# A change to a kernel

A Trainium2 kernel in raw Bass for eight cores. Each change is traced through the code before it is run; then its result is given, and at the end why.

## The inputs

From the reference program:

~~~python
D_MODEL = 1024
BATCH = 1
SEQ = 1024
DEPTH = 1
CHUNK = 64
MIX_WIDTH = D_MODEL
HG_HEADS = 4
HG_DK = 128
HG_DV = 128
HG_WIDTH = HG_HEADS * HG_DV
SW_HEADS = 8
SW_KV_HEADS = 2
SW_GROUP = SW_HEADS // SW_KV_HEADS
SW_HEAD_DIM = 64
SW_WIDTH = SW_HEADS * SW_HEAD_DIM
SW_WINDOW = 128
SW_WIN_CHUNKS = SW_WINDOW // CHUNK
IN_SIZES = (HG_HEADS * HG_DK, HG_HEADS * HG_DK, HG_WIDTH, HG_WIDTH,
            SW_WIDTH, SW_KV_HEADS * SW_HEAD_DIM, SW_KV_HEADS * SW_HEAD_DIM)
IN_OFFS = tuple(int(v) for v in np.cumsum((0,) + IN_SIZES))
IN_COLS = IN_OFFS[-1]
PEER_HEADS = 8
PEER_NKEYS = 128
PEER_NEXP = PEER_NKEYS * PEER_NKEYS
PEER_DKEY = 256
PEER_HALF = PEER_DKEY // 2
PEER_TOPK = 16
PEER_BLOCK = 128
RMS_EPS = 1e-6
kernel_name = "hymba_hgrn2_swa_peer_block"
_drawn_inputs = setup_inputs
def setup_inputs(seed: int = 0) -> dict:
    key = jax.random.key(seed)
    ks = jax.random.split(key, 13)
    f32 = jnp.float32
    nrm = lambda k, shp, sc: jax.random.normal(k, shp, f32) * sc
    return {
        "x": nrm(ks[0], (BATCH, SEQ, D_MODEL), 1.0),
        "norm1_g": 1.0 + nrm(ks[1], (DEPTH, D_MODEL), 0.02),
        "w_in": nrm(ks[2], (DEPTH, D_MODEL, IN_COLS), D_MODEL ** -0.5),
        "hg_lb_logits": nrm(ks[3], (DEPTH + 1, HG_HEADS * HG_DK), 1.0),
        "hg_norm_g": 1.0 + nrm(ks[4], (DEPTH, HG_WIDTH), 0.02),
        "sw_sinks": nrm(ks[5], (DEPTH, SW_HEADS), 0.5),
        "w_out": nrm(ks[6], (DEPTH, MIX_WIDTH, D_MODEL), MIX_WIDTH ** -0.5),
        "norm2_g": 1.0 + nrm(ks[7], (DEPTH, D_MODEL), 0.02),
        "peer_wq": nrm(ks[8], (DEPTH, D_MODEL, PEER_HEADS * PEER_DKEY), D_MODEL ** -0.5),
        "peer_subkeys": nrm(ks[9], (DEPTH, PEER_HEADS, 2, PEER_NKEYS, PEER_HALF), PEER_HALF ** -0.5),
        "peer_u": nrm(ks[10], (DEPTH, PEER_NEXP, D_MODEL), D_MODEL ** -0.5),
        "peer_v": nrm(ks[11], (DEPTH, PEER_NEXP, D_MODEL), PEER_HEADS ** -0.5),
        "final_norm_g": 1.0 + nrm(ks[12], (D_MODEL,), 0.02),
    }
def setup_inputs(seed=0):
    import zlib
    import numpy as np
    out = dict(_drawn_inputs(seed))
    spreads = {}
    factors = {'hg_norm_g': 9.397, 'sw_sinks': 24.164, 'final_norm_g': 24.101, 'norm2_g': 11.208}
    for name, (base, spread) in spreads.items():
        noise = np.random.default_rng([zlib.crc32(name.encode()), seed]).standard_normal(out[name].shape)
        drawn = base * np.exp(spread * noise) if base else spread * noise
        out[name] = __import__('jax').numpy.asarray(drawn.astype(out[name].dtype))
    for name, factor in factors.items():
        out[name] = (out[name] * factor).astype(out[name].dtype)
    return out
~~~

## The kernel

This version passes the check below. Parts that the changes do not touch are left out, as marked.

~~~python
from contextlib import ExitStack
import numpy as np
import concourse.bass as bass
from concourse import mybir
P = 128
F32 = mybir.dt.float32
U32 = mybir.dt.uint32
ALU = mybir.AluOpType
ACT = mybir.ActivationFunctionType
AX_X = mybir.AxisListType.X
NCORES = 8
D = 1024
SEQ = 1024
DC = D // P
HC = DC // 2
HG = 4
HW = HG * P
SW_HEADS, SW_KV, HD, T = 8, 2, 64, 64
GROUP = SW_HEADS // SW_KV
KV = 2 * SW_KV * HD
LEVELS = 6
PH, NKEYS, TOPK = 8, 128, 16
NHK = PH * TOPK
UNITS = PH // 2
# ... lines 25 to 29 left out
NEG = -3.0e38
SCRATCH = 4096
# ... lines 32 to 42 stand in the diff
def batch_of(column):
    return next(n for n, cols in enumerate(BATCHES) if column < cols.stop)
def is_own(n):
    return n % 4 == 0
def shape_constants():
# ... lines 48 to 54 left out
    for n in range(LEVELS):
# ... lines 56 to 58 left out
        to = u[:, None]
# ... lines 60 to 107 left out
def build(nc, a):
    with ExitStack() as ctx:
        def sb(name, shape, dt=F32):
            return ctx.enter_context(nc.sbuf_tensor(name, shape, dt))
# ... lines 112 to 118 left out
        tiny, unit, undo = sb("tiny", [P, 1]), sb("unit", [P, 1]), sb("undo", [P, 1])
        esink = sb("esink", [P, GROUP])
        stat, own_root = sb("stat", [P, 4, BLOCKS]), sb("own_root", [P, 2])
        lb2 = sb("lb2", [P, 2, HW])
        wzi = sb("wzi", [P, 2, DC, HW])
# ... lines 124 to 132 stand in the diff
        ke = pick[:, 0:LEVELS]
        attn = sb("attn", [P, HG, T])
        qT, kT, qb = sb("qT", [P, HG, T]), sb("kT", [P, HG, T]), sb("qb", [P, HG, T])
        state, btot = sb("state", [P, HG, P]), sb("btot", [P, HG])
        swq, kvn = sb("swq", [P, 2 * P]), sb("kvn", [P, 2, P])
# ... lines 138 to 144 stand in the diff
        qn, qnT = sb("qn", [P, 2, P]), sb("qnT", [P, 2, P])
        ss = sb("ss", [P, 2, 2, NKEYS])
        skT = sb("skT", [P, 2, 4, NKEYS])
        h2_a = sb("h2", [P, D])
# ... lines 149 to 160 left out
        sumsq, xstat = sb("sumsq", [P, 4]), sb("xstat", [P, 4, 4])
        chunk = DC * HW
# ... lines 163 to 175 stand in the diff
        e_silu, r_silu = oS, swT[:].rearrange("p i t -> p (i t)")
        onehot = rest[:].rearrange("p n (k m) -> p n k m", k=TOPK)
        xs = [xs_a[:], rz[:]]
        h2 = [h2_a[:], x2[0].rearrange("p c t -> p (c t)")]
        gf = ez[:]
        def bank(n, k=1, parts=None):
# ... lines 182 to 193 stand in the diff
        nat_in = [sem(f"nat_in{n}") for n in range(BLOCKS)]
        wq_in, sk_in = ([sem(f"{name}{n}") for n in range(PH)] for name in ("wq_in", "sk_in"))
        uv_in = [sem(f"uv_in{n}") for n in range(RING)]
        S = {n: sem(n) for n in ("tab lbsm lbps lb xe dup dup_sb raw lexp ss ms rs ready xg xp z cap ex f logf suf esuf acc kd i vp stp part qg e_silu x_silu silu "
# ... lines 198 to 203 left out
        def _(sp):
            def load(to, src, done):
                sp.dma_start(to, src).then_inc(done, 16)
# ... lines 207 to 213 left out
            def x_block(n):
                load(x2[XBUF[n]], a["xT"][ORDER[n]], x_in[n])
            def squares_input(k):
                load(natural[k], a["x"][ORDER[k]], nat_in[k])
# ... lines 218 to 224 stand in the diff
            squares_input(0)
            x_block(1)
# ... lines 227 to 235 left out
            load(w_swkv, a["w_swkv"], L["swkv_in"])
            for k in range(2, BLOCKS):
                squares_input(k)
            sp.wait_ge(S["i"], 2)
# ... lines 240 to 246 stand in the diff
            load(wout[:], a["w_out"], L["wout_in"])
# ... lines 248 to 257 stand in the diff
            load(st[:], a["alibi"][1], L["alibi_in"])
            sp.wait_ge(S["s_ps"], 1)
            keys_in(2)
# ... lines 261 to 273 stand in the diff
            sp.wait_ge(S["i"], BLOCKS)
            queries_in(6)
            sp.wait_ge(S["q_ps"], 5)
            queries_in(7)
            sp.wait_ge(S["s_ps"], 5)
            keys_in(6)
            sp.wait_ge(S["s_ps"], 6)
            keys_in(7)
            for g in range(2):
                sp.wait_ge(S["fin"], 1 + g)
                sp.dma_start(a["out"][g * T:(g + 1) * T, 0:HW], xs[g][0:T, :]).then_inc(L["out_sem"], 16)
            sp.wait_ge(L["out_sem"], 64)
        @block.gpsimd
        def _(pool):
            def scale_x(n):
                pool.wait_ge(x_in[n], 16)
                x = x2[XBUF[n]]
                nc.gpsimd.tensor_tensor(x, x, g1c.unsqueeze(2).broadcast_to([P, DC, P]), ALU.mult).then_inc(S["xp"], 1)
            def gather(s):
# ... lines 293 to 301 stand in the diff
            pool.wait_ge(x_in[0], 16)
# ... lines 303 to 309 stand in the diff
                    pool.wait_ge(S["rows"], 1)
                elif s == 1:
                    pool.wait_ge(S["rows"], 2)
                elif s == TOPK // 2:
                    pool.wait_ge(S["rows"], 3)
# ... lines 315 to 322 stand in the diff
            v = nc.vector
            lb, neg_omlb = lb2[:, 0, :], lb2[:, 1, :]
            def scale_x(n):
                dve.wait_ge(x_in[n], 16)
                for half in range(2):
                    cs = slice(half * HC, (half + 1) * HC)
                    x = x2[XBUF[n]][:, cs]
                    v.tensor_tensor(x, x, g1c[:, cs].unsqueeze(2).broadcast_to([P, HC, P]), ALU.mult).then_inc(S["xg"], 1)
            def inverse_norms(b):
# ... lines 332 to 338 left out
            def cap(n):
                dve.wait_ge(S["z"], n + 1)
                v.tensor_scalar(ez[:], z_bank(n), stat[:, 2, n:n + 1], ARG_CAP, ALU.mult, ALU.min).then_inc(S["cap"], 1)
            def keys_and_forget(n):
# ... lines 343 to 354 left out
            def decayed_keys(n):
                dve.wait_ge(S["esuf"], n + 1)
                to = kdo if is_own(n) else kd
                v.tensor_tensor(to[:], to[:], kk[:], ALU.mult).then_inc(S["kd"], 1)
# ... lines 359 to 374 left out
            def window_scores(g):
# ... lines 376 to 384 left out
            def window_probs(g):
                dve.wait_ge(S["p"], g + 1)
                s.step(v.reduce_sum(ssum[:, 0, :], st[:], AX_X))
                s.step(v.tensor_tensor(ssum[:, 0, :], ssum[:, 0, :], esink[:], ALU.add))
                s.step(v.reciprocal(ssum[:, 1, :], ssum[:, 0, :]))
                v.tensor_tensor(st[:], st[:], ssum[:, 1, :].unsqueeze(2).broadcast_to([P, GROUP, P]), ALU.mult).then_inc(S["pn"], 1)
            def decayed(g, h):
                n = HG * g + h
                dve.wait_ge(S["E"], n + 1)
                if h == 0:
                    dve.wait_ge(S["qT"], g + 1)
                    dve.wait_ge(S["kT"], g + 1)
# ... lines 397 to 403 left out
            def weights(g, h):
                n = HG * g + h
                dve.wait_ge(S["hs"], n + 1)
                scores = ps[OWN, B_LS[g], 0:(LEVELS + 1) * T].rearrange("p (n t) -> p n t", n=LEVELS + 1)
                s.step(v.tensor_tensor(pick[OWN], scores, level[OWN], ALU.mult))
                v.reduce_sum(attn[OWN, h, :], pick[OWN].rearrange("p n t -> p t n"), AX_X).then_inc(S["at"], 1)
# ... lines 410 to 429 left out
            def turned_x(g):
                dve.wait_ge(S["XT"], g + 1)
                if g > 0:
                    dve.wait_ge(S["q_ps"], UNITS)
# ... lines 434 to 439 left out
            def inverse_norm(k, where):
                mean, root, tmp = (xstat[:, m, k:k + 1] for m in range(3))
# ... lines 442 to 450 left out
            def grown_state(g):
# ... lines 452 to 455 left out
                for h in range(HG):
                    done = v.scalar_tensor_tensor(state[:, h, :], state[:, h, :], btot[:, h:h + 1],
# ... lines 458 to 521 left out
            def choose(k, n):
# ... lines 523 to 555 left out
            def slot(n):
                g = n // (NHK // 2)
                dve.wait_ge(uv_in[n % RING], 16 * (n // RING) + 16)
                if n % (NHK // 2) == 0:
                    dve.wait_ge(S["h2"], 2 * (g + 1))
                v.scalar_tensor_tensor(u[n % RING], u[n % RING], 1.0, h2[g], ALU.mult, ALU.mult,
                                       accum_out=dots[:, n:n + 1]).then_inc(S["dot"], 1)
            def chosen(k, lo, hi):
                for step in range(lo, hi):
                    choose(k, step)
            def slots(lo, hi):
                for n in range(lo, hi):
                    slot(n)
# ... lines 569 to 586 left out
            keys_and_forget(0)
            inverse_norms(1)
            cap(1)
# ... lines 590 to 600 stand in the diff
            keys_and_forget(2)
            window_probs(0)
            cap(3)
            weights(0, 0)
# ... lines 605 to 629 left out
            chosen(1, 0, 3)
            slot(1)
            chosen(1, 3, 6)
# ... lines 633 to 718 stand in the diff
            slot(50)
            first_x(1)
# ... lines 721 to 758 left out
        def _(act):
            s = Steps(act, act_steps)
            f = nc.scalar.activation
            copy = nc.scalar.copy
            def squares(k):
                act.wait_ge(nat_in[k], 16)
                f(natural[k], natural[k], ACT.Square, accum_out=stat[:, 0, k:k + 1]).then_inc(S["ss"], 1)
            def root(b):
                cols = BATCHES[b]
                act.wait_ge(S["ms"], b + 1)
                s.step(f(stat[:, 2, cols], stat[:, 1, cols], ACT.Ln))
                f(stat[:, 2, cols], stat[:, 2, cols], ACT.Exp, scale=-0.5).then_inc(S["rs"], 1)
            def exps(n):
                act.wait_ge(S["cap"], n + 1)
                s.step(f(ez[:], ez[:], ACT.Exp))
                s.step(f(rz[:], ez[:], ACT.Ln, bias=unit[:], scale=LN_SCALE))
                f(rz[:], rz[:], ACT.Exp, bias=undo[:], scale=-1.0).then_inc(S["ex"], 1)
# ... lines 776 to 780 left out
            def decay_suffix(n):
                act.wait_ge(S["suf"], n + 1)
                if n % 4 > 1:
                    act.wait_ge(S["stp"], n)
                elif n == 4:
                    act.wait_ge(S["kdv"], 1)
                f((kdo if is_own(n) else kd)[:], bank(B_SUF), ACT.Exp).then_inc(S["esuf"], 1)
            def values(n):
# ... lines 789 to 794 left out
                f((vo if is_own(n) else vp)[:], bank(B_I), ACT.Copy, scale=stat[:, 2, n:n + 1]).then_inc(S["vp"], 1)
            def own_roots(g):
                act.wait_ge(S["dup"], g + 1)
                copy(own_root[:, g:g + 1], bank(B_DUP[g])[:, 0:1]).then_inc(S["dup_sb"], 1)
# ... lines 799 to 807 stand in the diff
                    done = copy(lb2[:, k], bank(B_LB + k))
                done.then_inc(S["lb"], 1)
            def part_scaled(g):
                act.wait_ge(S["part"], g + 1)
                act.wait_ge(S["dup_sb"], g + 1)
                if g > 0:
                    act.wait_ge(S["on"], g)
                    act.wait_ge(S["raw"], 1)
                f(qg[:], raw_parts if g > 0 else bank(B_PART[g]), ACT.Copy, scale=own_root[:, g:g + 1]).then_inc(S["qg"], 1)
            def exps_silu(g):
                act.wait_ge(S["e_silu"], g + 1)
                s.step(f(e_silu, e_silu, ACT.Exp))
                s.step(f(r_silu, e_silu, ACT.Ln, bias=unit[:], scale=LN_SCALE))
                f(r_silu, r_silu, ACT.Exp, bias=undo[:], scale=-1.0).then_inc(S["x_silu"], 1)
            def window_scaled(g):
# ... lines 823 to 833 stand in the diff
            def keys_turned(g):
                act.wait_ge(S["KT"], g + 1)
                copy(kT[:], bank(B_KT[g])[:, 0:HG * T].rearrange("p (h t) -> p h t", h=HG)).then_inc(S["kT"], 1)
            def window_turned(g):
                act.wait_ge(S["TR"], g + 1)
                act.wait_ge(S["silu"], g + 1)
                copy(swT[:], bank(B_TR[g], 1, 4)).then_inc(S["swT"], 1)
# ... lines 841 to 844 left out
            def probs_turned(g):
                act.wait_ge(S["PT"], g + 1)
                copy(pT[:], bank(B_PT[g], 1, GROUP)).then_inc(S["pT"], 1)
            def window_mixed(g):
# ... lines 849 to 855 stand in the diff
                if n > 0:
                    act.wait_ge(S["hs"], n)
                f(dec[:].rearrange("p n t -> p (n t)"), bank(B_D[g])[:, 0:(LEVELS + 1) * T], ACT.Exp).then_inc(S["E"], 1)
# ... lines 859 to 862 left out
            def output_root():
                act.wait_ge(S["oms"], 1)
                s.step(f(ostat[OWN, 1, :], ostat[OWN, 0, :], ACT.Ln))
                f(ostat[OWN, 1, :], ostat[OWN, 1, :], ACT.Exp, scale=-0.5).then_inc(S["ors"], 1)
# ... lines 867 to 873 left out
            def x_root(k):
                act.wait_ge(S["xms"], k + 1)
                s.step(f(xstat[:, 1, k:k + 1], xstat[:, 0, k:k + 1], ACT.Ln))
                f(xstat[:, 1, k:k + 1], xstat[:, 1, k:k + 1], ACT.Exp, scale=-0.5).then_inc(S["xrs"], 1)
            def peer_queries(k):
                act.wait_ge(S["q_ps"], k + 1)
                if k > 0:
                    act.wait_ge(S["qT_ps"], k)
                copy(qn[:].rearrange("p n d -> p (n d)"), bank(B_Q)[:, 0:2 * P]).then_inc(S["qn"], 1)
            def peer_turned(k):
                act.wait_ge(S["qT_ps"], k + 1)
                if k > 0:
                    act.wait_ge(S["s_ps"], k)
                copy(qnT[:].rearrange("p n d -> p (n d)"), bank(B_Q)[:, 2 * P:4 * P]).then_inc(S["qnT"], 1)
            def peer_scores(k):
                act.wait_ge(S["s_ps"], k + 1)
                act.wait_ge(S["xroot"], k // UNITS + 1)
                if k > 1:
                    act.wait_ge(S["sx"], k - 1)
                f(ss[:, k % 2].rearrange("p n d -> p (n d)"), bank(B_S)[:, 0:2 * P], ACT.Copy,
                  scale=xstat[:, 1, k // UNITS:k // UNITS + 1]).then_inc(S["ss_sb"], 1)
            def normed_rows(g):
                act.wait_ge(S["H2"], g + 1)
                act.wait_ge(S["xroot"], g + 1)
                for half in range(2):
                    f(h2[g][:, half * HW:(half + 1) * HW], bank(B_H2[g] + half), ACT.Copy, scale=xstat[:, 1, g:g + 1]).then_inc(S["h2"], 1)
            def gate_exps(k):
                act.wait_ge(S["sx"], k + 1)
                f(gates[:, k, :], gates[:, k, :], ACT.Exp).then_inc(S["gx"], 1)
            def slot(n):
# ... lines 904 to 911 left out
                f(diag[:, n % DIAGS], pair[:, 0:T], ACT.Copy, scale=wts[:, n % DIAGS:n % DIAGS + 1]).then_inc(S["diag"], 1)
            def second_half_out(g):
                act.wait_ge(S["fin"], g + 1)
                act.dma_start(a["out"][g * T:(g + 1) * T, HW:D], xs[g][T:, :]).then_inc(L["out_sem"], 16)
            def exps_and_logs():
                nc.scalar.preload_act_table_set("natural_log_exp_and_others")
            def slots(lo, hi):
                for n in range(lo, hi):
                    slot(n)
# ... lines 921 to 926 left out
            f(lb2[0:1], lb2[0:1], ACT.Exp).then_inc(S["lexp"], 1)
# ... lines 928 to 935 stand in the diff
            exps(1)
            keys_turned(0)
# ... lines 938 to 957 stand in the diff
            window_exps(0)
            log_forget(2)
            probs_turned(0)
            exps(3)
# ... lines 962 to 968 left out
            decay_suffix(3)
            level_decays(0, 3)
            values(3)
            own_roots(1)
# ... lines 973 to 979 stand in the diff
            peer_queries(0)
            peer_turned(0)
            peer_scores(0)
            exps(4)
            peer_queries(1)
            queries_turned(1)
# ... lines 986 to 1056 stand in the diff
            slots(51, 53)
            peer_queries(4)
# ... lines 1059 to 1093 left out
        def _(pe):
            mm, tr = nc.tensor.matmul, nc.tensor.transpose
# ... lines 1096 to 1099 left out
                    pe.wait_ge(S["xp"], n)
# ... lines 1101 to 1108 stand in the diff
                    done = mm(z_bank(n), x2[XBUF[n]][:, c, :], wzi[:, 0, c, :], start=(c == 0), stop=(c == DC - 1))
                if hi == DC:
                    done.then_inc(S["z"], 1)
            def values(n, lo=0, hi=DC):
# ... lines 1113 to 1118 stand in the diff
                    done = mm(bank(B_I), x2[XBUF[n]][:, c, :], wzi[:, 1, c, :], start=(c == 0), stop=(c == DC - 1))
                if hi == DC:
                    done.then_inc(S["i"], 1)
            def suffix(n):
# ... lines 1123 to 1139 left out
            def state_step(n):
                pe.wait_ge(S["kd"], n + 1)
                pe.wait_ge(S["vp"], n + 1)
                if n == 4:
                    pe.wait_ge(S["state"], 2)
                    pe.wait_ge(S["mixsw"], 2)
# ... lines 1146 to 1156 left out
            def total_decays():
                pe.wait_ge(S["acc"], 5)
                pe.wait_ge(S["qnT"], UNITS)
# ... lines 1160 to 1162 left out
            def keys_turned(g):
# ... lines 1164 to 1171 left out
            def queries_turned(g):
# ... lines 1173 to 1175 left out
                else:
                    pe.wait_ge(S["raw"], 1)
# ... lines 1178 to 1180 left out
            def queries_and_gate(g, lo=0, hi=DC):
                if g == 0:
                    pe.wait_ge(S["cap"], 2)
# ... lines 1184 to 1194 left out
            def window_projected(g):
                if g == 0:
                    pe.wait_ge(L["swq_in"], 16)
# ... lines 1198 to 1205 stand in the diff
                        mm(to[kv * T:(kv + 1) * T, 0:KV], x[:, c, T:], w_swq[:, c, kv * KV:(kv + 1) * KV], start=(c == 0), stop=(c == DC - 1))
                for c in range(DC):
                    done = mm(to[:, KV:2 * KV], x[:, c, :], w_swkv[:, c, :], start=(c == 0), stop=(c == DC - 1))
                done.then_inc(S["swkv"], 1)
# ... lines 1210 to 1216 stand in the diff
                for n in range(2):
                    tr(to[:, n, :], swq[:, n * P:(n + 1) * P], ident[:])
                tr(to[:, 2, :], kvn[:, 0, :], ident[:])
                mm(to[0:T, 3, :], kvn[:, 0, T:], ident[:], start=True, stop=True)
                mm(to[T:, 3, :], kvn[:, 0, 0:T], ident[:], start=True, stop=True).then_inc(S["TR"], 1)
            def window_scores(g):
# ... lines 1223 to 1227 left out
                for n in range(2):
                    for odd in range(2):
                        rows_of = slice(odd * T, (odd + 1) * T)
                        for kv in range(SW_KV):
                            ts = slice(kv * T, (kv + 1) * T)
# ... lines 1233 to 1235 left out
            def probs_turned(g):
                pe.wait_ge(S["pn"], g + 1)
                for i in range(GROUP):
                    done = tr(bank(B_PT[g], 1, GROUP)[:, i, :], st[:, i, :], ident[:])
                done.then_inc(S["PT"], 1)
            def window_outputs(g):
# ... lines 1242 to 1248 left out
                done.then_inc(S["OT"], 1)
            def level_sums(g, h):
                n = HG * g + h
                if h == 0:
                    pe.wait_ge(S["logf"], 4 * g + 1)
                    pe.wait_ge(S["qT"], g + 1)
                    pe.wait_ge(S["kT"], g + 1)
# ... lines 1256 to 1259 left out
                mm(bank(B_D[g])[:, 0:(LEVELS + 1) * T], ffo[OWN, h * P:(h + 1) * P], sums[OWN], start=True, stop=True).then_inc(S["Dp"], 1)
            def level_scores(g, h):
# ... lines 1262 to 1269 left out
                mm(ps[OWN, B_LS[g], LEVELS * T:(LEVELS + 1) * T], kT[:, h, :], qT[:, h, :], start=True, stop=True).then_inc(S["hs"], 1)
# ... lines 1271 to 1283 left out
            def outputs_turned(g):
                pe.wait_ge(S["on"], g + 1)
                pe.wait_ge(S["E"], HG * (g + 1))
                if g > 0:
                    pe.wait_ge(S["vp"], BLOCKS)
# ... lines 1289 to 1291 left out
            def mixed_out(g, part, mix):
                if part == 1:
                    pe.wait_ge(S["mixsw"], g + 1)
                    if g == 0:
                        pe.wait_ge(L["wout_in"], 16)
                    else:
                        pe.wait_ge(S["cap"], BLOCKS)
# ... lines 1299 to 1312 left out
            def halves_summed(k, where):
# ... lines 1314 to 1322 stand in the diff
                for cc in range(HC):
                    if k % UNITS == 0 and cc == HC // 2:
                        pe.wait_ge(S["hT"], 2 * (k // UNITS) + 2)
# ... lines 1326 to 1330 left out
                done.then_inc(S["q_ps"], 1)
            def peer_turned(k):
                pe.wait_ge(S["qn"], k + 1)
                for n in range(2):
                    done = tr(bank(B_Q)[:, (2 + n) * P:(3 + n) * P], qn[:, n, :], ident[:])
                done.then_inc(S["qT_ps"], 1)
            def peer_scores(k):
# ... lines 1338 to 1348 stand in the diff
                pe.wait_ge(S["esuf"], 4 * (g + 1))
# ... lines 1350 to 1355 left out
            def slot(n):
                g, m = divmod(n, NHK // 2)
                pe.wait_ge(S["diag"], n + 1)
                for half in range(2):
                    done = mm(bank(B_ACC[g])[half * T:(half + 1) * T], diag[:, n % DIAGS], vr[n % RING][:, half * HW:(half + 1) * HW],
                              start=(m == 0), stop=(m == NHK // 2 - 1))
                done.then_inc(S["vd"], 1)
            def slots(lo, hi):
                for n in range(lo, hi):
                    slot(n)
# ... lines 1366 to 1376 left out
            def own_roots(g):
                pe.wait_ge(L["tables_in"], 32)
                pe.wait_ge(S["ready"], len(BATCHES) if g > 0 else 1)
# ... lines 1380 to 1387 stand in the diff
            keys_turned(0)
            suffix(0)
# ... lines 1390 to 1392 left out
            state_step(0)
            suffix(1)
# ... lines 1395 to 1401 stand in the diff
            level_sums(0, 0)
            window_scores(0)
            forgets(3)
# ... lines 1405 to 1434 left out
            peer_turned(0)
            peer_scores(0)
            peer_queries(1)
# ... lines 1438 to 1546 stand in the diff
            slot(47)
            mixed_out(1, 1, mix_sw)
# ... lines 1549 to 1585 left out
def lay_out(inputs):
# ... lines 1587 to 1599 left out
    small = [arr(g)[0].reshape(DC, P).T for g in ("norm1_g", "norm2_g")] + [arr("hg_norm_g")[0].reshape(HG, P).T]
# ... lines 1601 to 1627 left out
~~~

## The check

Each version is built for the chip and then run in the instruction-level simulator with its race detector on. The run must end, and the outputs must be finite and agree with the reference within bounds. A version can fail by a data race, a semaphore race, a deadlock, NaN or inf, wrong values, a read of memory that it has not written, or a refusal by the build. The simulator fills memory that was never written with NaN and refuses most reads of bytes that still belong to an earlier tile.

## Change 1, to the kernel above

~~~diff
--- before.py
+++ after.py
@@ -32,11 +32,10 @@
 RING = 7
 DIAGS = 8
 ORDER = [3, 2, 1, 0, 7, 6, 5, 4]
-XBUF = [0, 1, 1, 0, 1, 0, 1, 0]
+XBUF = [0, 1, 1, 0, 1, 0, 2, 1]
 BLOCKS = len(ORDER)
 BATCHES = [slice(0, 1), slice(1, 2), slice(2, 4), slice(4, 8)]
-QUARTER = [0, 1, 2, 3, 3, 0, 1, 2]
-KEYS_AT = [0, 1, 0, 1, 1, 0, 1, 0]
+QUARTER = [0, 1, 2, 3, 2, 3, 0, 1]
 SMALL = 2 * DC + HG + GROUP + TOPK
 PARTS = {"q": (0, HW), "z": (HW, HW), "i": (2 * HW, HW), "gate": (3 * HW, HW),
          "swq": (4 * HW, SW_HEADS * HD), "swkv": (4 * HW + SW_HEADS * HD, KV)}
@@ -124,9 +123,9 @@
         pool_mem = sb("pool", [P, 3 * DC * HW + DC * KV])
         wout = sb("wout", [P, DC, D])
         wq_a_mem = sb("wq_a", [P, DC * HW])
-        x_mem = sb("xblk", [P, 2 * DC * P + SMALL])
-        x2 = [x_mem[:, n * DC * P:(n + 1) * DC * P].rearrange("p (c t) -> p c t", c=DC) for n in (1, 0)]
-        x_first, small = x_mem[:, DC * P:], x_mem[:, 2 * DC * P:]
+        x_mem = sb("xblk", [P, 3 * DC * P + SMALL])
+        x2 = [x_mem[:, n * DC * P:(n + 1) * DC * P].rearrange("p (c t) -> p c t", c=DC) for n in (2, 0, 1)]
+        x_first, small = x_mem[:, 2 * DC * P:], x_mem[:, 3 * DC * P:]
         g1c, g2c, hgnc, sink, iota = (small[:, at:at + n] for at, n in ((0, DC), (DC, DC), (2 * DC, HG), (2 * DC + HG, GROUP), (2 * DC + HG + GROUP, TOPK)))
         ez, rz, ff, ffo, acc, kk, vp, vo, kd, kdo = (sb(n, [P, HW]) for n in ("ez", "rz", "ff", "ffo", "acc", "kk", "vp", "vo", "kd", "kdo"))
         dec, pick = sb("dec", [P, LEVELS + 1, T]), sb("pick", [P, LEVELS + 1, T])
@@ -138,7 +137,7 @@
         swT = sb("swT", [P, 4, P])
         st = sb("st", [P, GROUP, P])
         ssum, ostat = sb("ssum", [P, 2, GROUP]), sb("ostat", [P, 3, HG])
-        mix_hg, mix_sw = sb("mix_hg", [P, HG, T]), sb("mix_sw", [P, HG, T])
+        mix_hg, mix_sw = qb, kvn[:].rearrange("p n d -> p (n d)").rearrange("p (c t) -> p c t", c=HG)
         qg = sb("qg", [P, HW])
         xs_a = sb("xs", [P, HW])
         hT = sb("hT", [P, HC, 2, T])
@@ -163,13 +162,13 @@
         def streamed(at, width):
             return pool_mem[:, at:at + DC * width].rearrange("p (c n) -> p c n", c=DC)
         w_q, w_gate, w_swq, w_swkv = streamed(0, HW), streamed(2 * chunk, HW), streamed(chunk, HW), streamed(3 * chunk, KV)
-        rings = [pool_mem[:, 3 * chunk:3 * chunk + 2 * D]]
-        rings += [m[:, n * 2 * D:(n + 1) * 2 * D] for m, n in ((wq_a_mem, 0), (wq_a_mem, 1), (pool_mem, 0), (pool_mem, 1), (pool_mem, 2), (pool_mem, 3))]
+        rings = [m[:, n * 2 * D:(n + 1) * 2 * D] for m, n in ((wq_a_mem, 0), (wq_a_mem, 1), (pool_mem, 0), (pool_mem, 1), (pool_mem, 2), (pool_mem, 3))]
+        rings.append(pool_mem[:, 3 * chunk:3 * chunk + 2 * D])
         u, vr = [r[:, 0:D] for r in rings], [r[:, D:2 * D] for r in rings]
         wq_a = wq_a_mem[:].rearrange("p (c n) -> p c n", c=DC)
-        wq_of = [wq_a, w_q, w_swq, w_gate, w_gate, wzi[:, 0], wzi[:, 1], w_gate]
+        wq_of = [wq_a, w_q, w_gate, wzi[:, 0], w_gate, wzi[:, 0], wzi[:, 1], w_gate]
         x_own = [x2[0], wq_a_mem[:, 0:DC * P].rearrange("p (c t) -> p c t", c=DC)]
-        raw_parts, raw_swq, raw_kv = h2_a[:, 0:HW], h2_a[:, HW:HW + KV], h2_a[:, HW + KV:]
+        raw_parts = h2_a[:, 0:HW]
         natural = [wout[:, k, :] for k in range(BLOCKS)]
         pT = swT
         oS = st[:].rearrange("p i t -> p (i t)")
@@ -182,12 +181,12 @@
             v = ps[:, n:n + k, :].rearrange("p a b -> p (a b)")
             return v if parts is None else v.rearrange("p (h t) -> p h t", h=parts)
         B_I, B_SUF, B_KDV, B_Q, B_S = 1, 2, 3, 6, 7
-        B_PART, B_SWKV, B_QT, B_KT, B_TR, B_SC, B_PT, B_OT = (4, 6), (5, 7), (6, 5), (7, 5), (7, 2), (4, 2), (7, 3), (5, 3)
+        B_PART, B_SWKV, B_QT, B_KT, B_TR, B_SC, B_PT, B_OT = (4, 6), (5, 1), (6, 5), (7, 5), (7, 2), (4, 2), (7, 3), (5, 3)
         B_D, B_LS, B_O, B_ON, B_Y, B_XT, B_H2, B_ACC = (6, 5), (4, 5), (7, 5), (6, 1), (5, 0), (4, 1), (2, 2), (4, 5)
         B_END, B_LB, B_DUP, B_BT = 0, 6, (5, 6), 6
         OWN = slice(T, P)
         def z_bank(n):
-            return bank(4 if n == 1 else 0)
+            return bank({1: 4, 6: B_Q}.get(n, 0))
         L = {n: sem(n) for n in ("x4_in wz0_in wz1_in wz2_in wz3_in wi0_in wi1_in wi2_in wi3_in lb_in q0_in q1_in gate0_in gate1_in swq_in swkv_in tables_in alibi_in "
                                  "wout_in xs_in gf_in out_sem").split()}
         x_in = [sem(f"x_in{n}") for n in range(BLOCKS)]
@@ -218,7 +217,7 @@
             def queries_in(unit):
                 load(wq_of[unit], a["w_query"][QUARTER[unit]], wq_in[unit])
             def keys_in(unit):
-                load(skT[:, KEYS_AT[unit]], a["subkeysT"][:, 4 * QUARTER[unit]:4 * QUARTER[unit] + 4], sk_in[unit])
+                load(skT[:, unit % 2], a["subkeysT"][:, 4 * QUARTER[unit]:4 * QUARTER[unit] + 4], sk_in[unit])
             load(x_first, a["x_first"], x_in[0])
             load(lb2[0:1].rearrange("p k n -> p (k n)"), a["hg_lb_logits"], L["lb_in"])
             projection_in(0, "z")
@@ -240,7 +239,7 @@
             x_block(2)
             sp.wait_ge(S["silu"], 1)
             load(st[:], a["alibi"][0], L["alibi_in"])
-            sp.wait_ge(S["swkv"], 2)
+            sp.wait_ge(S["swkv"], 1)
             x_block(3)
             load(xs[0], a["x_own"][0], L["xs_in"])
             sp.wait_ge(S["ss"], BLOCKS)
@@ -248,10 +247,11 @@
             keys_in(0)
             keys_in(1)
             sp.wait_ge(S["part"], 2)
-            for unit in range(UNITS):
+            for unit in range(3):
                 queries_in(unit)
             sp.wait_ge(S["i"], 3)
             x_block(4)
+            x_block(6)
             sp.wait_ge(S["i"], 4)
             x_block(5)
             sp.wait_ge(S["silu"], 2)
@@ -261,13 +261,9 @@
             sp.wait_ge(S["s_ps"], 2)
             keys_in(3)
             sp.wait_ge(S["i"], 5)
-            x_block(6)
-            sp.wait_ge(S["i"], 6)
             x_block(7)
             sp.wait_ge(S["z"], BLOCKS)
-            queries_in(5)
-            sp.wait_ge(S["s_ps"], 3)
-            keys_in(5)
+            queries_in(3)
             sp.wait_ge(S["f"], BLOCKS)
             load(xs[1], a["x_own"][1], L["xs_in"])
             load(gf, a["gf"], L["gf_in"])
@@ -293,9 +289,11 @@
                 if s >= RING:
                     pool.wait_ge(S["vd"], s - RING + 1)
                 elif s == 0:
+                    pool.wait_ge(S["q_ps"], 1)
+                elif s == 2:
+                    pool.wait_ge(S["q_ps"], 2)
+                elif s == 4:
                     pool.wait_ge(S["swkv"], 2)
-                elif s % 2 == 1:
-                    pool.wait_ge(S["q_ps"], (s + 1) // 2)
                 at = lead_row[:] if s == 0 else rows[:, s // TOPK, s % TOPK:s % TOPK + 1]
                 pool.indirect_dma_start(rings[s % RING], None, a["peer_uv"],
                                         bass.IndirectOffsetOnAxis(ap=at, axis=0)).then_inc(uv_in[s % RING], 16)
@@ -303,7 +301,7 @@
             scale_x(1)
             pool.wait_ge(L["x4_in"], 16)
             nc.gpsimd.tensor_tensor(x_own[1], x_own[1], g1c.unsqueeze(2).broadcast_to([P, DC, P]), ALU.mult).then_inc(S["xe"], 1)
-            for n in range(2, 6):
+            for n in (2, 3, 4, 6, 5):
                 scale_x(n)
             for s in range(NHK):
                 if s == 0:
@@ -315,8 +313,8 @@
                 elif s % TOPK == 0:
                     pool.wait_ge(S["rows"], s // TOPK + 3)
                 gather(s)
-                if s in (16, 27):
-                    scale_x(6 if s == 16 else 7)
+                if s == 18:
+                    scale_x(7)
         @block.vector
         def _(dve):
             s = Steps(dve, dve_steps)
@@ -590,11 +588,11 @@
             dve.wait_ge(L["tables_in"], 32)
             decayed_keys(0)
             keys_and_forget(1)
-            inverse_norms(2)
             cap_silu(0)
             decayed_keys(1)
             add_to_later(1)
             silu(0)
+            inverse_norms(2)
             cap(2)
             window_scores(0)
             decayed(0, 0)
@@ -633,86 +631,83 @@
             slot(2)
             chosen(1, 6, 10)
             slot(3)
-            chosen(1, 10, 13)
+            chosen(1, 10, 12)
             slot(4)
-            chosen(1, 13, 15)
-            slots(5, 7)
+            window_scores(1)
+            slot(5)
+            chosen(1, 12, 15)
+            slot(6)
             decayed(1, 0)
             slot(7)
+            cap(5)
             choose(1, 15)
             slot(8)
             chosen(2, 0, 2)
             slot(9)
-            window_scores(1)
+            chosen(2, 2, 4)
             slot(10)
             weights(1, 0)
             slot(11)
-            chosen(2, 2, 4)
+            window_probs(1)
+            decayed_keys(4)
             slot(12)
-            cap(5)
-            choose(2, 4)
+            keys_and_forget(5)
             slot(13)
-            chosen(2, 5, 8)
+            chosen(2, 4, 6)
             slot(14)
-            chosen(2, 8, 10)
+            chosen(2, 6, 9)
             slot(15)
-            window_probs(1)
+            chosen(2, 9, 11)
             slot(16)
-            decayed_keys(4)
-            keys_and_forget(5)
+            decayed(1, 1)
+            cap(6)
             slot(17)
-            decayed(1, 1)
+            chosen(2, 11, 13)
             slot(18)
-            chosen(2, 10, 12)
-            slot(19)
-            chosen(2, 12, 14)
-            slot(20)
             add_to_later(5)
-            choose(2, 14)
+            chosen(2, 13, 15)
+            slots(19, 21)
+            weights(1, 1)
+            decayed_keys(5)
             slot(21)
-            cap(6)
-            slot(22)
-            weights(1, 1)
-            slots(23, 25)
-            decayed_keys(5)
             keys_and_forget(6)
-            slots(25, 28)
+            slots(22, 24)
+            cap(7)
+            slots(24, 27)
             decayed(1, 2)
+            slot(27)
+            choose(2, 15)
             slot(28)
-            choose(2, 15)
-            slot(29)
-            cap(7)
-            chosen(3, 0, 2)
-            slot(30)
             add_to_later(6)
-            chosen(3, 2, 4)
+            slots(29, 31)
+            weights(1, 2)
             slot(31)
-            weights(1, 2)
+            decayed_keys(6)
             slot(32)
-            decayed_keys(6)
-            chosen(3, 4, 6)
-            slot(33)
             keys_and_forget(7)
-            slot(34)
+            slots(33, 35)
+            chosen(3, 0, 3)
+            slot(35)
+            chosen(3, 3, 6)
+            slot(36)
+            decayed(1, 3)
+            slot(37)
             chosen(3, 6, 9)
-            slot(35)
-            chosen(3, 9, 12)
-            slot(36)
-            chosen(3, 12, 15)
-            slot(37)
-            decayed(1, 3)
-            slots(38, 40)
+            slot(38)
             add_to_later(7)
-            slots(40, 42)
+            chosen(3, 9, 11)
+            slot(39)
+            chosen(3, 11, 13)
+            slot(40)
             weights(1, 3)
+            chosen(3, 13, 15)
+            slot(41)
             decayed_keys(7)
-            slots(42, 44)
+            slots(42, 45)
             choose(3, 15)
-            slots(44, 46)
             dve.wait_ge(S["stp"], BLOCKS)
             grown_state(1)
-            slot(46)
-            slots(47, 49)
+            slots(45, 49)
             outputs(1)
             slot(49)
             mixed(1)
@@ -799,9 +794,6 @@
             def second_parts():
                 act.wait_ge(S["part"], 2)
                 copy(raw_parts, bank(B_PART[1])).then_inc(S["raw"], 1)
-            def second_window():
-                act.wait_ge(S["swkv"], 2)
-                copy(h2_a[:, HW:], bank(B_SWKV[1])[:, 0:2 * KV]).then_inc(S["raw"], 1)
             def lower_bounds():
                 act.wait_ge(S["lbps"], 1)
                 for k in range(2):
@@ -823,11 +815,10 @@
                 act.wait_ge(S["swkv"], g + 1)
                 act.wait_ge(S["dup_sb"], g + 1)
                 if g > 0:
-                    act.wait_ge(S["OT"], g)
-                    act.wait_ge(S["raw"], 2)
+                    act.wait_ge(S["y"], g)
                 to = bank(B_SWKV[g])
-                f(swq[:], raw_swq if g > 0 else to[:, 0:KV], ACT.Copy, scale=own_root[:, g:g + 1])
-                f(kvn[:].rearrange("p n d -> p (n d)"), raw_kv if g > 0 else to[:, KV:2 * KV], ACT.Copy, scale=stat[:, 2, 4 * g:4 * g + 1]).then_inc(S["kv_sb"], 1)
+                f(swq[:], to[:, 0:KV], ACT.Copy, scale=own_root[:, g:g + 1])
+                f(kvn[:].rearrange("p n d -> p (n d)"), to[:, KV:2 * KV], ACT.Copy, scale=stat[:, 2, 4 * g:4 * g + 1]).then_inc(S["kv_sb"], 1)
             def queries_turned(g):
                 act.wait_ge(S["QT"], g + 1)
                 copy(qT[:], bank(B_QT[g])[:, 0:HG * T].rearrange("p (h t) -> p h t", h=HG)).then_inc(S["qT"], 1)
@@ -849,7 +840,7 @@
                 act.wait_ge(S["OT"], g + 1)
                 if g > 0:
                     act.wait_ge(S["y"], g)
-                copy(mix_sw[:], bank(B_OT[g])[:, 0:HG * T].rearrange("p (h t) -> p h t", h=HG)).then_inc(S["mixsw"], 1)
+                copy(mix_sw, bank(B_OT[g])[:, 0:HG * T].rearrange("p (h t) -> p h t", h=HG)).then_inc(S["mixsw"], 1)
             def level_decays(g, h):
                 n = HG * g + h
                 act.wait_ge(S["Dp"], n + 1)
@@ -928,8 +919,8 @@
             squares(0)
             root(0)
             lower_bounds()
+            exps(0)
             squares(1)
-            exps(0)
             values(0)
             root(1)
             log_forget(0)
@@ -938,20 +929,18 @@
             decay_suffix(0)
             own_roots(0)
             values(1)
-            squares(2)
-            squares(3)
             log_forget(1)
-            root(2)
             part_scaled(0)
             exps_silu(0)
             decay_suffix(1)
-            squares(4)
+            squares(2)
+            squares(3)
+            root(2)
             second_parts()
             window_scaled(0)
-            second_window()
-            for k in range(5, BLOCKS):
+            queries_turned(0)
+            for k in range(4, BLOCKS):
                 squares(k)
-            queries_turned(0)
             window_turned(0)
             exps(2)
             level_decays(0, 0)
@@ -973,7 +962,6 @@
             output_squares(0)
             output_root()
             part_scaled(1)
-            window_scaled(1)
             exps_silu(1)
             x_squares(0)
             x_root(0)
@@ -986,71 +974,69 @@
             normed_rows(0)
             peer_turned(1)
             gate_exps(0)
+            window_scaled(1)
+            peer_scores(1)
             log_forget(4)
             peer_queries(2)
-            peer_scores(1)
-            slot(0)
+            slots(0, 2)
+            keys_turned(1)
+            window_turned(1)
             peer_turned(2)
-            slot(1)
-            keys_turned(1)
-            slot(2)
+            slots(2, 4)
             peer_scores(2)
-            slot(3)
-            peer_queries(3)
             slot(4)
             exps_and_logs()
             level_decays(1, 0)
             gate_exps(1)
-            window_turned(1)
-            slot(5)
-            peer_turned(3)
-            slot(6)
-            peer_scores(3)
-            slot(7)
-            values(4)
-            slots(8, 15)
+            slots(5, 10)
             exps_and_logs()
             window_exps(1)
+            decay_suffix(4)
             exps(5)
-            decay_suffix(4)
-            level_decays(1, 1)
-            slots(15, 17)
-            values(5)
-            slots(17, 19)
+            slots(10, 12)
+            values(4)
+            slots(12, 15)
             exps_and_logs()
             log_forget(5)
+            level_decays(1, 1)
+            slot(15)
             probs_turned(1)
-            slots(19, 23)
-            window_mixed(1)
+            slots(16, 19)
             exps_and_logs()
             decay_suffix(5)
             exps(6)
-            slots(23, 27)
+            slot(19)
+            window_mixed(1)
+            slots(20, 25)
             exps_and_logs()
             log_forget(6)
             level_decays(1, 2)
+            exps(7)
             gate_exps(2)
-            slots(27, 31)
+            slots(25, 27)
+            values(5)
+            peer_queries(3)
+            slots(27, 30)
             exps_and_logs()
             decay_suffix(6)
-            exps(7)
-            slots(31, 33)
+            peer_turned(3)
+            slots(30, 33)
+            peer_scores(3)
+            slots(33, 35)
             values(6)
-            slots(33, 36)
             exps_and_logs()
             log_forget(7)
             level_decays(1, 3)
-            slots(36, 40)
+            slots(35, 39)
             exps_and_logs()
             decay_suffix(7)
-            gate_exps(3)
-            slots(40, 42)
+            slots(39, 42)
             values(7)
-            slots(42, 44)
+            slot(42)
             exps_and_logs()
             total_decays()
-            slot(44)
-            slots(45, 48)
+            gate_exps(3)
+            slots(43, 48)
             output_squares(1)
             slots(48, 51)
             x_squares(1)
@@ -1101,8 +1087,10 @@
             def forgets(n, lo=0, hi=DC):
                 if lo == 0:
                     x_ready(n)
-                    if n > 1:
-                        pe.wait_ge(S["cap"], n)
+                    if n == 6:
+                        pe.wait_ge(S["qnT"], 3)
+                    elif n > 1:
+                        pe.wait_ge(S["cap"], min(n, 6))
                 for c in range(lo, hi):
                     if n == 0 and c % 2 == 0:
                         pe.wait_ge(L[f"wz{c // 2}_in"], 16)
@@ -1113,6 +1101,8 @@
                 if lo == 0:
                     if n > 0:
                         pe.wait_ge(S["vp"], n)
+                    if n == 4:
+                        pe.wait_ge(S["kv_sb"], 2)
                 for c in range(lo, hi):
                     if n == 0 and c % 2 == 0:
                         pe.wait_ge(L[f"wi{c // 2}_in"], 16)
@@ -1198,8 +1188,8 @@
                     pe.wait_ge(L["swkv_in"], 16)
                     pe.wait_ge(S["dup_sb"], 1)
                 else:
-                    pe.wait_ge(S["kT"], 1)
-                x = x_own[g]
+                    pe.wait_ge(S["vp"], 4)
+                x = x2[XBUF[4 * g]]
                 to = bank(B_SWKV[g])
                 for c in range(DC):
                     for kv in range(SW_KV):
@@ -1210,7 +1200,7 @@
             def window_turned(g):
                 pe.wait_ge(S["kv_sb"], g + 1)
                 if g == 0:
-                    pe.wait_ge(S["raw"], 2)
+                    pe.wait_ge(S["kT"], 1)
                 else:
                     pe.wait_ge(S["h2"], 2)
                 to = bank(B_TR[g], 1, 4)
@@ -1314,9 +1304,11 @@
                 pe.wait_ge(S["xsq"], k + 1)
                 mm(bank(where)[:, 0:1], pair[:], sumsq[:, k:k + 1], start=True, stop=True).then_inc(S["xpr"], 1)
             def peer_queries(k):
-                pe.wait_ge(wq_in[k if k != 4 else 3], 16)
+                pe.wait_ge(wq_in[k if k not in (4, 5) else k - 2], 16)
                 if k > 0:
                     pe.wait_ge(S["qnT"], k)
+                if k == 3:
+                    pe.wait_ge(S["cap"], 7)
                 if k % UNITS == 0:
                     pe.wait_ge(S["dup_sb"], 2)
                     pe.wait_ge(S["hT"], 2 * (k // UNITS) + 1)
@@ -1338,11 +1330,11 @@
                 pe.wait_ge(S["qnT"], k + 1)
                 if k > 0:
                     pe.wait_ge(S["ss_sb"], k)
-                pe.wait_ge(sk_in[k if k != 4 else 3], 16)
+                pe.wait_ge(sk_in[k if k not in (4, 5) else k - 2], 16)
                 for n in range(2):
                     for par in range(2):
                         ts = slice(par * T, (par + 1) * T)
-                        done = mm(bank(B_S)[ts, n * P:(n + 1) * P], qnT[:, n, ts], skT[:, KEYS_AT[k], 2 * par + n, :], start=True, stop=True)
+                        done = mm(bank(B_S)[ts, n * P:(n + 1) * P], qnT[:, n, ts], skT[:, k % 2, 2 * par + n, :], start=True, stop=True)
                 done.then_inc(S["s_ps"], 1)
             def normed_rows(g):
                 pe.wait_ge(S["state"], 2 + g)
@@ -1380,8 +1372,9 @@
                 if g > 0:
                     pe.wait_ge(S["E"], HG)
                 mm(bank(B_DUP[g])[:, 0:1], pair[OWN], stat[OWN, 2, 4 * g:4 * g + 1], start=True, stop=True).then_inc(S["dup"], 1)
-            forgets(0)
+            forgets(0, 0, 6)
             lower_bounds()
+            forgets(0, 6, DC)
             values(0)
             forgets(1)
             values(1, 0, HC)
@@ -1395,7 +1388,6 @@
             queries_and_gate(1)
             state_step(1)
             window_projected(0)
-            window_projected(1)
             queries_turned(0)
             forgets(2)
             window_turned(0)
@@ -1438,109 +1430,110 @@
             queries_turned(1)
             normed_rows(0)
             peer_turned(1)
+            window_projected(1)
+            peer_scores(1)
             peer_queries(2)
-            peer_scores(1)
-            values(4, 0, 2)
-            peer_turned(2)
             slot(0)
             keys_turned(1)
+            window_turned(1)
+            peer_turned(2)
             slot(1)
-            peer_scores(2)
-            values(4, 2, 4)
+            forgets(5, 0, 2)
             slot(2)
             level_sums(1, 0)
-            peer_queries(3)
+            window_scores(1)
+            peer_scores(2)
+            forgets(5, 2, 3)
             slot(3)
-            window_turned(1)
-            peer_turned(3)
-            values(4, 4, 5)
+            forgets(5, 3, 5)
             slot(4)
             joined_x(0)
-            peer_scores(3)
+            forgets(5, 5, 6)
             slot(5)
-            values(4, 5, DC)
+            forgets(5, 6, DC)
             slot(6)
-            window_scores(1)
-            forgets(5, 0, 2)
+            suffix(4)
+            values(4, 0, 1)
             slot(7)
-            forgets(5, 2, 4)
+            values(4, 1, 3)
             slot(8)
             level_scores(1, 0)
-            forgets(5, 4, 5)
+            values(4, 3, 5)
             slot(9)
-            forgets(5, 5, 7)
+            values(4, 5, DC)
             slot(10)
-            forgets(5, 7, DC)
-            values(5, 0, 1)
+            forgets(6, 0, 2)
             slot(11)
-            suffix(4)
-            values(5, 1, 2)
+            forgets(6, 2, 4)
             slot(12)
             level_sums(1, 1)
-            values(5, 2, 4)
+            forgets(6, 4, 5)
             slot(13)
-            values(5, 4, 6)
+            probs_turned(1)
+            forgets(6, 5, 7)
             slot(14)
+            forgets(6, 7, DC)
+            slot(15)
+            forgets(7, 0, 2)
+            slot(16)
+            suffix(5)
+            slot(17)
+            window_outputs(1)
+            forgets(7, 2, 3)
+            slot(18)
+            level_scores(1, 1)
+            forgets(7, 3, 5)
+            slot(19)
+            forgets(7, 5, DC)
+            slot(20)
+            values(5, 0, 2)
+            slot(21)
+            state_step(4)
+            values(5, 2, 3)
+            slot(22)
+            level_sums(1, 2)
+            values(5, 3, 5)
+            slot(23)
+            values(5, 5, 6)
+            slot(24)
             values(5, 6, DC)
-            slot(15)
-            forgets(6, 0, 2)
-            slot(16)
-            forgets(6, 2, 4)
-            slot(17)
-            probs_turned(1)
-            forgets(6, 4, 5)
-            slot(18)
-            forgets(6, 5, 7)
-            slot(19)
-            forgets(6, 7, DC)
-            level_scores(1, 1)
-            slot(20)
-            suffix(5)
-            slot(21)
-            window_outputs(1)
+            slot(25)
+            peer_queries(3)
+            slot(26)
+            suffix(6)
+            slot(27)
+            state_step(5)
+            peer_turned(3)
+            slot(28)
+            level_scores(1, 2)
             values(6, 0, 2)
-            slot(22)
+            slot(29)
             values(6, 2, 4)
-            slot(23)
-            forgets(7, 0, 2)
-            slot(24)
-            level_sums(1, 2)
-            state_step(4)
-            slot(25)
-            forgets(7, 2, 4)
-            slot(26)
-            state_step(5)
-            forgets(7, 4, 5)
-            slot(27)
-            forgets(7, 5, DC)
-            slot(28)
-            suffix(6)
-            slot(29)
-            level_scores(1, 2)
-            values(6, 4, 5)
             slot(30)
-            values(6, 5, DC)
-            slots(31, 33)
+            peer_scores(3)
+            values(6, 4, 6)
+            slot(31)
+            values(6, 6, DC)
+            slot(32)
             level_sums(1, 3)
-            slot(33)
+            slots(33, 35)
+            state_step(6)
+            slot(35)
             values(7, 0, 2)
-            slot(34)
-            state_step(6)
-            values(7, 2, 3)
-            slot(35)
-            values(7, 3, 5)
             slot(36)
-            values(7, 5, 7)
+            suffix(7)
             slot(37)
-            suffix(7)
+            values(7, 2, 4)
             slot(38)
-            values(7, 7, DC)
+            level_scores(1, 3)
+            values(7, 4, 6)
             slot(39)
-            level_scores(1, 3)
-            slots(40, 42)
+            values(7, 6, DC)
+            slot(40)
             total_decays()
-            slots(42, 44)
+            slots(41, 43)
             state_step(7)
+            slot(43)
             slots(44, 47)
             outputs_inside(1)
             outputs_from_state(1)
~~~

### Trace

1. Inventory of the diff.
   - Constants: XBUF gets a third buffer (block 6 to x2[2], block 7 to x2[1]). QUARTER is permuted and KEYS_AT dropped.
   - Memory: x_mem grows by 1024 columns. mix_hg becomes qb, mix_sw a view of kvn. The rings rotate, wq_of changes, raw_swq/raw_kv go.
   - Banks: B_SWKV[1] moves 7 to 1; z_bank(6) becomes bank 6.
   - SP: swkv wait 2 to 1, three early query loads, x_block(6) beside x_block(4), units 3 and 5 changed.
   - Pool: new gather gates, scale order (2,3,4,6,5), scale_x(7) after gather 18.
   - DVE, ACT and PE: reordered schedules, second_window removed, window_projected(1) late, new waits on cap, qnT, kv_sb, vp, y and kT.

2. Space. x_mem adds 4096 bytes and the two mix tensors give back 2048, so growth is 2 KiB per partition. Many allocations are left out, so no total can be formed.

3. x buffers. x2 is columns 2048.., 0.., 1024..; x_first starts at 2*DC*P and ends with `small`, matching x2[0].
   - Block 3 to x2[0] waits swkv 1; window_projected(0) follows the earlier PE readers of that buffer, and matmuls complete in program order.
   - Block 4 to x2[1] waits i 3. Block 5 to x2[0] waits i 4. Block 6 goes to fresh x2[2].
   - Block 7 to x2[1] waits i 5; window_projected(1), which reads x2[XBUF[4]], precedes values(4) on PE. Closed.

4. Rings against query weights. Rings 0 and 1 are wq_a: gather 0 waits `q_ps` 1. Rings 2 and 3 are w_q: gather 2 waits q_ps 2. Rings 4 and 5 are w_swq and ring 6 is w_swkv: gather 4 waits swkv 2. Units 2 and 4 share w_gate with quarter 2. Units 3 and 5 share wzi[:,0] with quarter 3, loaded after z 8. Unit 6 waits i 8, unit 7 waits q_ps 5. The waits use wq_in[k-2]. Keys 2, 3, 6 and 7 land in slots 0, 1, 0, 1 after s_ps 1, 2, 5, 6, and units 4 and 5 read slots 0 and 1. All agree.

5. Does a query load collide with x_own[1] in wq_a? It follows part 2, queries_and_gate(1)'s semaphore, and window_projected(1) no longer reads x_own[1]. Closed.

6. Aliases. window_mixed(g) writes kvn after OT g+1, when window_outputs(g) is done. window_scaled(1) rewrites kvn after y 1, the guard window_mixed(1) also carries for the old mix. qb's writers are partly left out. DVE's second-group `decayed` work follows choose on queries that depend on the first group's output, hence after mixed_out(0). Nothing printed breaks this.

7. Bank 1. window_projected(1) waits vp 4, so ACT has read values(3). values(4) waits kv_sb 2, so both reads in window_scaled(1) are done. Bank 7: window_turned(0) waits kT 1, the read of B_KT[0]. The printed waits on `raw` reach only 1, and second_parts supplies that.

8. Bank 6. forgets(6) waits qnT 3, after unit 2's last copy. peer_queries(3) waits cap 7, which is cap(6). forgets(7) on bank 0 waits cap 6, which is cap(5), the last reader there. total_decays waits qnT 4. Good.

9. Cycles?
   - Gather 18 waits vd 12, so scale_x(7) can run. x_block(7) waits i 5, met after PE slot 9, and forgets(7) starts after slot 15.
   - queries_in(3) waits z 8, met after slot 19; peer_queries(3) stands after slot 25.
   - ACT values(5) and peer_queries(3) stand before ACT slot 27; PE offers both before its slot 26. State steps 5, 6 and 7 find vp at ACT positions before slots 27, 35 and 42, while PE asks after slots 27, 34 and 42.
   - decay_suffix(6) waits stp 6, offered after PE slot 27, and stands after ACT slot 29.
   - ACT peer_scores(3) stands before slot 33 and DVE chosen(3) after slot 34.
   - Moved inverse_norms(2) on DVE and squares/root(2) on ACT both follow the first silu and decay stages. No cycle appears.

10. Pool count. The body is `tensor_tensor(...).then_inc(S["xp"], 1)`. Old order 1,2,3,4,5,... gave block n at count n. New order 1,2,3,4,6,5,7 gives xp = 5 on block 6 and xp = 6 on block 5. The readiness helper still ends in `pe.wait_ge(S["xp"], n)` and is not in the diff. So does forgets(5) wait for block 5?

11. By numbers: forgets(5,0,2) asks xp >= 5, met when block 6 in x2[2] is scaled. It reads x2[XBUF[5]] = x2[0], which scale_x(5) rewrites in place and announces with the sixth increment. scale_x(5) also waits for x_in[5], whose DMA goes out only after i 4, later than block 6's. The count does not cover the write. forgets(6) asks 6 and forgets(7) asks 7; both are covered.

12. Does another edge close it? forgets(5) stands after PE slot(1), hence after diag 2, the dots and uv_in of gathers 0 and 1, which Pool issues after scale_x(5). That chain starts at a DMA issue. No gather waits on xp, only on rows and q_ps. The Trainium skill's GPSIMD page says consecutive Pool instructions are no barrier between Q7 cores, and that completion gates only what waits on the instruction's semaphore. Issue after scale_x(5) is therefore not completion of it. In time the scaling is very likely finished, so values would come out right; in the ordering graph the edge is missing.

13. Could forgets(4) or window_projected(1) carry the edge? They need only xp 4. The vp and cap waits come from other engines that do not observe the sixth increment. The sole remaining cover is Pool program order into the gather.

14. Forecast. Ring, bank and weight reuse close on printed waits and no deadlock is seen. The outstanding fault is forgets(5) reading x2[0] under xp >= 5 while scale_x(5) signals 6. A race detector that takes order only from completion semaphores should report PE's read against Pool's in-place write. If it accepts Pool issue order through gathers 0 and 1, the version runs clean with right values. The first reading is somewhat more likely.

Verdict before the run: it fails with a data race (chance of passing: 42 in 100).

### Result

The version failed with a data race.

~~~text
RaceCondition: Single-core race (core 0)
READ(xblk) without proper synchronization with prior op WRITE(xblk) which is Pool instruction #12, but this READ is only synchronized with Pool instructions through #11.
Prior Instruction I-142 :  PL TensorTensor wait:S[x_in5]>=16 out=[dt.float32@xblk_set+2048:[[3112, 128], [1, 1024]]] in=[dt.float32@xblk_set+2048:[[3112, 128], [1, 1024]], dt.float32@xblk_set+3072:[[3112, 128], [1, 8], [0, 128]]] op=AluOpType.mult  update:S[xp]++1
Current Instruction I-3632 :  PE Matmult wait:S[cap]>=5 out=[dt.float32@ps_set:[[4096, 128], [1, 512]]] in=[dt.float32@wzi_set:[[8192, 128], [1, 512]], dt.float32@xblk_set+2048:[[3112, 128], [1, 128]]] start_tensor_calc=True stop_tensor_calc=False tile_size=(128, 128) tile_position=(0, 0) 
~~~

## Trying a fix

Step 11 already found this fault: Pool #12, the in-place write at `xblk+2048` under `x_in5`, is `scale_x(5)`, sixth to raise `xp`. The PE read of I-3632 (`cap>=5`, `forgets(5)`) covers only #11, `scale_x(6)`. Scaling in numerical order makes every `xp` count match its block.

~~~diff
--- before.py
+++ after.py
@@ -302,5 +302,5 @@
             pool.wait_ge(L["x4_in"], 16)
             nc.gpsimd.tensor_tensor(x_own[1], x_own[1], g1c.unsqueeze(2).broadcast_to([P, DC, P]), ALU.mult).then_inc(S["xe"], 1)
-            for n in (2, 3, 4, 6, 5):
+            for n in range(2, 7):
                 scale_x(n)
             for s in range(NHK):
~~~

With order 1 to 7, `xp` 5 covers block 5, `xp` 6 block 6 and `xp` 7 block 7. Both scalings still precede every gather, and x_block(5) waits only for `i` 4, so no new cycle appears. Memory is unchanged. The remaining risk is a second fault hidden behind this race, likely in the reordered schedules, the `qb` and `kvn` aliases or the moved banks, whose guards are partly left out. Chance of passing: 70 in 100.

The patched version passed the check.

The run confirms that numerical order removes the reported race and that no second fault fails the check; the patched version was not run on a chip. The patch cures the fault. It gives up scaling block 6 ahead of block 5. By the printed code a wait for `xp` 6 in `forgets(5)` would also cover the write; that version was not run. The clause before the run, "waits only for `i` 4", is false: x_block(5) also stands behind SP's earlier waits, such as `part` 2.

## Why change 1 failed

The rule, from the code and the message together: to the race detector a wait covers the increments it counts, and Pool issue order alone into a gather does not show Pool's earlier compute complete. Before the change, blocks 1 to 7 were scaled in order, so block n was the nth increment.

On a chip, gathers 0 and 1 sit behind `scale_x(5)`, so the scaling has probably landed before `forgets(5)`.

The trace in hindsight. The forecast was right, and steps 10 and 11 decided it.

Step 12 has one false clause, "only on rows and q_ps": gather 4 also waits `swkv` 2, and gathers from 7 on wait `vd`. No gather waits on `xp`, so its conclusion stands. The doubt in step 14, whether the detector accepts Pool issue order through gathers 0 and 1, is settled: it does not.

Step 6 rested partly on left-out writers of qb, and step 2 on unseen allocations. The patched version, which keeps both, shows that neither fails the check.

To carry over. When a change permutes the order in which one engine processes items that share a counting semaphore, recount which item brings the semaphore to each awaited value, and check that each consumer of an item still waits for a count that includes that item's own increment. A higher count serves too, as `forgets(6)` shows with `xp` 6 when block 6 was fifth.
